# A change to a kernel

A Trainium2 kernel in Tile. Each change is traced through the code before it is run; then its result is given, and at the end why.

## The inputs

From the reference program:

~~~python
D_MODEL = 1024
BATCH = 1
SEQ = 256
DEPTH = 2
HEAD_DIM = 64
A_HEADS = 8
A_KV_HEADS = 2
A_GROUP = A_HEADS // A_KV_HEADS
A_WINDOW = 128
A_BLOCK = 128
A_BAND_BLOCKS = 3
B_HEADS = 8
GRID_W = 64
B_MAX_ROWS = 8
B_WIN_C = 16
B_QBLOCK_C = 16
B_KBAND_C = 32
FFN_HIDDEN = -(-8 * D_MODEL // (3 * 256)) * 256
ROPE_THETA = 10000.0
EPS = 1e-6
NEG = -1e30
A_Q_W = A_HEADS * HEAD_DIM
A_KV_W = A_KV_HEADS * HEAD_DIM
B_W = B_HEADS * HEAD_DIM
IN_WIDTHS = [A_Q_W, A_KV_W, A_KV_W, B_W, B_W, B_W, D_MODEL, D_MODEL]
IN_COLS = sum(IN_WIDTHS)
IN_SPLITS = np.cumsum(IN_WIDTHS)[:-1].tolist()
N_HEADS_A = 8
HEAD_DIM_A = 64
D_A = N_HEADS_A * HEAD_DIM_A
ATTN_PATTERNS = ((128, 1), (512, 4), (2048, 16))
ATTN_BLOCK = 128
NUM_BUCKETS = 32
MAX_DISTANCE = 2048
N_HEADS_M = 4
HEAD_DIM_M = 128
D_M = N_HEADS_M * HEAD_DIM_M
CONV_K = 4
MLSTM_CHUNK = 128
P_IN = 3 * D_A + 2 * D_M
D_FF = 2816
N_EXPERTS = 8
TOP_K = 2
D_FF_E = 3584
N_DENSE = (DEPTH + 1) // 2
N_MOE = DEPTH // 2
def setup_inputs(seed=0):
    out = dict(first_inputs(seed))
    for name, value in second_inputs(seed + 1).items():
        if name != "x":
            out[name + "_2"] = value
    return out
def setup_inputs(seed=0):
    import zlib
    import numpy as np
    out = dict(_drawn_inputs(seed))
    spreads = {}
    factors = {'attn_norm_g': 7.415,
     'q_norm_a': 8.0,
     'k_norm_a': 8.0,
     'sink_a': 8.0,
     'q_norm_b': 8.0,
     'k_norm_b': 8.0,
     'rel_bias_b': 2.836,
     'rel_bias_2': 3.507,
     'b_gate_2': 8.0,
     'conv_b_2': 8.0,
     'm_norm_g_2': 25.453,
     'router_b_2': 8.0}
    for name, (base, spread) in spreads.items():
        noise = np.random.default_rng([zlib.crc32(name.encode()), seed]).standard_normal(out[name].shape)
        drawn = base * np.exp(spread * noise) if base else spread * noise
        out[name] = __import__('jax').numpy.asarray(drawn.astype(out[name].dtype))
    for name, factor in factors.items():
        out[name] = (out[name] * factor).astype(out[name].dtype)
    return out
~~~

## The kernel

This version passes the check below. Parts that the changes do not touch are left out, as marked.

~~~python
import contextlib
import math
import numpy as np
import concourse.bass as bass
import concourse.tile as tile
from concourse import mybir
F32 = mybir.dt.float32
F32R = mybir.dt.float32r
I32 = mybir.dt.int32
AF = mybir.ActivationFunctionType
ALU = mybir.AluOpType
AX = mybir.AxisListType
S, D, NL, FF, FE, NE = 256, 1024, 2, 2816, 3584, 8
NEG = -1e30
ALPHA = (2.0 * NL) ** 0.25
TWO_PI = 2.0 * math.pi
MAGIC = 12582912.0
_BUFS = {
    "raw": 4, "wh": 5, "wl": 5, "s2": 24, "bc": 2, "tiny": 40, "mm": 4, "ax": 4,
    "gqb": 2, "hg": 2, "ropeg": 4, "taps": 2, "wif": 2, "bif": 2, "stats": 2, "rms": 4,
}
_AHEAD = 3
_WAIT = {"g": 2, "h": 3, "y": 2, "a": 0, "q": 4, "k": 3, "b": 2, "s0": 1, "s1": 1, "s2": 2, "s3": 2, "o": 1, "mix": 3, "u": 3, "x": 2, "n0": 2, "n1": 1}
_WAIT.update({f"m{i}": 1 for i in range(15)})
_WAIT.update({"q": 5, "s3": 3, "n0": 3, "m0": 0, "m2": 2})
_PAIRS = 3
# ... lines 27 to 33 stand in the diff
def _constants():
    p = np.arange(128)
    cols = {}
    cols["ident"] = np.eye(128)
    cols["inv"] = np.tile((10000.0 ** (-np.arange(32, dtype=np.float64) / 32))[None, :], (128, 1))
    key = np.arange(S)[None, :]
    far = np.where(np.abs(key[:, :128] + 128 - p[:, None]) <= 128, 0.0, NEG)
    cols["mask"] = np.concatenate([far.T, np.zeros((128, 128)), far], axis=1)
    low = p[None, :] <= p[:, None]
    cols["cmask"] = np.where(low, 0.0, NEG)
    cols["cmaskT"] = np.where(low.T, 0.0, NEG)
    cols["upper"] = (p[:, None] <= p[None, :]).astype(float)
# ... lines 46 to 51 stand in the diff
        cols[k] = v.astype(np.float32)
        _COLS[k] = (at, at + v.shape[1])
        at += v.shape[1]
    return np.ascontiguousarray(np.concatenate(list(cols.values()), axis=1))
_CST = _constants()
def _multiplicity():
    p = np.arange(128)[:, None]
    dist = np.concatenate([p - np.arange(128)[None, :], p + 128 - np.arange(256)[None, :]], axis=1)
    c = (
        ((dist >= 0) & (dist <= 128)).astype(int)
# ... lines 62 to 64 left out
    return np.where(c > 0, np.log(np.maximum(c, 1)), NEG).astype(np.float32)
# ... lines 66 to 79 left out
class Weights:
    def __init__(self):
        self.pieces, self.parts = [], []
        self.size = {}
    def add(self, blocks, w, e):
        name = "wpre" if e is None else "wexp"
        per, sub = 2048 // w, 1024 // w
        for i in range(0, len(blocks), per):
            part = blocks[i : i + per]
            n = len(part)
            key = (name, e)
            at = self.size.get(key, 0)
            self.size[key] = at + 128 * n * w
            for j in range(0, n, sub):
                self.parts.append((len(self.pieces), j, min(sub, n - j)))
            self.pieces.append((name, e, at, n, w, part))
class Stream:
    def __init__(self, k, order, e=None):
        self.k, self.order, self.e = k, order, e
        self.used = self.split = self.loaded = self.over = 0
        self.raw, self.ready = {}, {}
        self.to_pool = 0
        self.done, self.held, self.lead = -1, True, _AHEAD
        self.slots, last, used = [], {}, {}
        ring, many = ["raw"] * _BUFS["raw"], {"raw": _BUFS["raw"], "s2": _GROUPS}
# ... lines 105 to 111 stand in the diff
            ring.append(a)
            used[a] = used.get(a, -1) + 1
            slot = a, used[a] % many.get(a, 1)
            self.slots.append((a, last.get(slot, -1)))
            last[slot] = i
    def room(self, a, n, w):
        k = self.k
        if a == "raw":
            return [k.tl(k.ring, "raw", [128, n, w])], n
        if a == "bc":
            return [k.row(1024).rearrange("p (n w) -> p n w", w=w) for _ in range(2)], 1024 // w
        if a == "s2":
            return [k.s2(1, 512) for _ in range(n)], 1
        at = 2048 * int(a)
        return [k.wide[:, at : at + n * w].rearrange("p (n w) -> p n w", w=w)], n
    def load(self, upto):
        k = self.k
        while self.loaded < len(self.order.pieces) and (self.loaded < upto or self.slots[self.loaded][1] <= self.done):
            if self.held and self.slots[self.loaded][0] == "bc":
                return
            name, e, at, n, w, _ = self.order.pieces[self.loaded]
            size = 128 * n * w
            a = self.slots[self.loaded][0]
            if name == "wpre":
                src = k.io[name][at : at + size].rearrange("(p n c) -> p n c", p=128, n=n)
            else:
                e = self.e if e < 0 else e
                src = k.io[name][bass.ds(e, 1), at : at + size].rearrange("o (p n c) -> (o p) n c", p=128, n=n)
            tiles, per = self.room(a, n, w)
            for i, raw in enumerate(tiles):
# ... lines 142 to 144 left out
    def ahead(self, upto):
        k = self.k
        nc = k.nc
        parts = self.order.parts
        while self.split < min(upto, len(parts)):
            p, j, m = parts[self.split]
# ... lines 151 to 153 left out
            wh = k.tl(k.ring, "wh", [128, m, w], F32R)
            wl = k.tl(k.ring, "wl", [128, m, w], F32R)
            engine = nc.gpsimd if self.to_pool > 0 or e is not None and self.split % _EVERY == 0 else nc.vector
            self.to_pool -= 1
            step = min(m, per)
            for i in range(0, m, step):
# ... lines 160 to 162 left out
                engine.tensor_tensor(l, raw, h.bitcast(F32), op=ALU.subtract)
            self.ready[self.split] = [(wh[:, i], wl[:, i]) for i in range(m)]
            self.split += 1
            if self.split == len(parts) or parts[self.split][0] != p:
# ... lines 167 to 176 left out
class Transposed:
    def __init__(self, k, make):
        self.k, self.make = k, make
        self.tiles = None
        self.gens, self.r, self.rh = {}, [None, None], [None, None]
    def parts(self):
        if self.tiles is None:
            k = self.k
            self.tiles = [k.tl(k.keep, tag, [128, 8, S], F32R) for tag in ("xTh", "xTl")]
        return self.tiles
    def feed(self, t, n):
        self.gens[t, n] = None
        self.gens[t, n] = self.k.go(self.make(t, n, self))
    def cut(self, t, n, src):
        hi, lo = (a[:, 4 * n : 4 * n + 4, 128 * t : 128 * t + 128] for a in self.parts())
        self.k.split_T(lambda i: src[:, 128 * i : 128 * i + 128], 4, hi, lo)
    def all(self):
        self.k.finish(*self.gens.values())
    def __call__(self, t, k):
        self.k.finish(self.gens[t, k // 4])
        hi, lo = self.parts()
        return hi[:, k, 128 * t : 128 * t + 128], lo[:, k, 128 * t : 128 * t + 128]
class Kernel:
    def __init__(self, tc, io, upto="all", orders=None):
        self.tc, self.nc, self.io = tc, tc.nc, io
        self.upto = upto
        self.dry = orders is None
        self.orders = [Weights(), Weights()] if orders is None else orders
# ... lines 205 to 209 left out
    def tl(self, pool, tag, shape, dt=F32):
        self.uid += 1
        if self.dry:
            return _Nothing()
        return pool.tile(list(shape), dt, tag=tag, name=f"{tag}_{self.uid}", bufs=_BUFS.get(tag, 1))
    def s2(self, *shape, dt=F32):
        return self.tl(self.work, "s2", [128, *shape], dt)
    def row(self, *shape):
        return self.tl(self.work, "bc", [128, *shape])
    def tiny(self, *shape):
        return self.tl(self.small, "tiny", [128, *shape])
    def ax(self, *shape):
        return self.tl(self.psum, "ax", [128, *shape])
    def mm(self, *shape):
        return self.tl(self.psum, "mm", [128, *shape])
    def c(self, name):
        a, b = _COLS[name]
        return self.cst[:, a:b]
    def bcast_row(self, dst, src, queue=None):
        (queue or self.nc.gpsimd).dma_start(dst, src.partition_broadcast(128))
    def go(self, gen):
        self.side.append(gen)
        self.step(gen)
        return gen
# ... lines 234 to 242 left out
    def wait(self, name):
        for _ in range(_WAIT[name]):
# ... lines 245 to 255 left out
    def parts(self, n, w=512):
        sub = 1024 // w
        for j in range(0, n, sub):
            m = min(sub, n - j)
            yield j, ([(_Nothing(), _Nothing())] * m if self.dry else self.stream.next())
# ... lines 261 to 263 left out
    def mac(self, out, x, w, first, last):
        nc = self.nc
        (xh, xl), (wh, wl) = x, w
        nc.tensor.matmul(out, xh, wh, start=first, stop=False)
        nc.tensor.matmul(out, xh, wl, start=False, stop=False)
        nc.tensor.matmul(out, xl, wh, start=False, stop=last)
    def project(self, lhs, nk, cols, done, k0=0, w=512, outer=0):
        self.begin([(128 * (k0 + k), cols) for k in range(nk)], w)
        sub = 1024 // w
        out = [None, None]
        def part(t, j, blocks):
            if out[t] is None:
                out[t] = self.mm(w)
            for i, b in enumerate(blocks):
# ... lines 278 to 284 left out
        gen = self.parts(nk, w)
        for _ in range(inner):
# ... lines 287 to 290 left out
        rest = list(gen)
        for t in range(2):
            for j, blocks in rest:
# ... lines 294 to 296 left out
    def project_T(self, xT, arr, l, c0, done):
        nc = self.nc
        self.begin([(128 * k, [(arr, (l,), c0, 512)]) for k in range(8)])
        out = [self.mm(2, S) for _ in range(2)]
        xT.all()
        hi, lo = xT.parts()
        for j, blocks in self.parts(8):
            for c in range(4):
                o = out[c // 2][:, c % 2]
                z = slice(128 * c, 128 * c + 128)
                for i, (wh, wl) in enumerate(blocks):
                    k = j + i
                    kw = dict(skip_group_check=True)
# ... lines 310 to 324 left out
    def rstd(self, ss, shape, scale, eps):
        nc = self.nc
        r = self.tiny(*shape)
        nc.gpsimd.tensor_scalar(r, ss, scale, eps, op0=ALU.mult, op1=ALU.add)
        mh = self.mhalf
        nc.gpsimd.tensor_tensor(r, r, mh.to_broadcast([128, *shape]), op=ALU.pow)
        return r
    def split_T(self, src, n, hi, lo, scale=None):
        nc = self.nc
        ps = self.ax(n, 128)
        for i in range(n):
            nc.tensor.transpose(ps[:, i], src(i), self.c("ident"))
        if scale is None:
            nc.scalar.copy(hi, ps)
            nc.vector.tensor_tensor(lo, ps, hi.bitcast(F32), op=ALU.subtract)
        else:
            nc.scalar.activation(hi, ps, AF.Copy, scale=scale)
            nc.vector.scalar_tensor_tensor(lo, ps, scale, hi.bitcast(F32), op0=ALU.mult, op1=ALU.subtract)
    def to_T(self, src, n, dst):
        nc = self.nc
        ps = self.ax(n, 128)
# ... lines 346 to 352 left out
    def scaled(self, g):
        ss = [self.tiny(2) for _ in range(2)]
        def f(t, n, xT):
# ... lines 356 to 359 left out
            junk = self.wide[:, 5648:5904].bitcast(mybir.dt.bfloat16)
            nc.scalar.activation(junk, self.x[t][:, z], AF.Square, accum_out=ss[t][:, n : n + 1])
            if n:
                s = ss[t]
                r = self.tl(self.small, "rms", [128, 2])
                nc.gpsimd.tensor_tensor(s[:, 0:1], s[:, 0:1], s[:, 1:2], op=ALU.add)
                nc.gpsimd.tensor_scalar(s[:, 0:1], s[:, 0:1], 1.0 / D, 1e-6, op0=ALU.mult, op1=ALU.add)
                nc.gpsimd.tensor_tensor(r[:, 0:1], s[:, 0:1], self.mhalf, op=ALU.pow)
                nc.gpsimd.tensor_scalar(r[:, 1:2], r[:, 0:1], 0.5, None, op0=ALU.mult)
                xT.r[t], xT.rh[t] = r[:, 0:1], r[:, 1:2]
# ... lines 370 to 376 stand in the diff
            V = nc.vector
            x = self.x[t]
            V.bn_stats(st[t][:, n], x[:, 512 * n : 512 * n + 512])
            if n == 0:
                yield from self.until_set(xT.gens, (t, 1))
                yield from self.until(xT.gens[t, 1])
                return
            mv = self.tiny(2)
            V.bn_aggr(mv, st[t])
            r = self.rstd(mv[:, 1:2], (1,), 1.0, 1e-5)
            if t == 0 and not self.dry:
                self.stream.to_pool = _POOL
            Z = [slice(512 * i, 512 * i + 512) for i in range(2)]
            for z in Z:
                V.scalar_tensor_tensor(x[:, z], x[:, z], mv[:, 0:1], g[:, z], op0=ALU.subtract, op1=ALU.mult)
            for z in Z:
                V.scalar_tensor_tensor(x[:, z], x[:, z], r, b[:, z], op0=ALU.mult, op1=ALU.add)
# ... lines 394 to 401 stand in the diff
            yield
    def rope_tables(self):
        nc = self.nc
        pos = self.tiny(2)
        V = nc.gpsimd
        V.tensor_copy(pos, self.pos)
        ang, n, nh, nl, t0 = [self.s2(2, 32) for _ in range(5)]
        def less(a, v):
            V.tensor_scalar(t0, a, v, None, op0=ALU.mult)
            V.tensor_tensor(ang, ang, t0, op=ALU.subtract)
# ... lines 412 to 414 left out
        V.tensor_scalar(n, n, MAGIC, None, op0=ALU.subtract)
        V.tensor_scalar(nh, n, 1.0 / 4096, MAGIC, op0=ALU.mult, op1=ALU.add)
        V.tensor_scalar(nh, nh, MAGIC, 4096.0, op0=ALU.subtract, op1=ALU.mult)
        V.tensor_tensor(nl, n, nh, op=ALU.subtract)
        rest, parts = TWO_PI, []
        for _ in range(4):
            m, e = math.frexp(rest)
            v = math.ldexp(round(math.ldexp(m, 11)), e - 11)
            parts.append(v)
            rest -= v
        for v in parts[:3]:
            for part in (nh, nl):
                less(part, v)
        less(n, parts[3])
        V.tensor_scalar(n, ang, 1.0 / TWO_PI, MAGIC, op0=ALU.mult, op1=ALU.add)
        V.tensor_scalar(n, n, MAGIC, None, op0=ALU.subtract)
        for v in parts:
            less(n, v)
        for _ in range(5):
            yield
        nc.vector.tensor_scalar(ang, ang, 3.1415925, -3.1415925, op0=ALU.min, op1=ALU.max)
        cos = self.tl(self.small, "cos", [128, 2, 32])
        sin = self.tl(self.small, "sin", [128, 2, 32])
        nsin = self.tl(self.small, "nsin", [128, 2, 32])
# ... lines 439 to 445 left out
    def rope_gains(self, g, scale):
        V = self.nc.vector
        gc = self.tl(self.small, "ropeg", [128, 2, 64])
        gs = self.tl(self.small, "ropeg", [128, 2, 64])
        for half in range(2):
            a = slice(32 * half, 32 * half + 32)
            b = slice(32 - 32 * half, 64 - 32 * half)
            ga = g[:, None, a].to_broadcast([128, 2, 32])
            gb = g[:, None, b].to_broadcast([128, 2, 32])
# ... lines 455 to 457 left out
    def head_norm(self, ps, nh, scale):
# ... lines 459 to 461 left out
        ss = self.tiny(nh)
        nc.scalar.activation(q, v, AF.Square, scale=scale)
        nc.vector.reduce_sum(ss, q, axis=AX.X)
# ... lines 465 to 469 left out
        nc.vector.tensor_tensor(q, v, r[:, :, None].to_broadcast([128, nh, 64]), op=ALU.mult)
        return q
    def rope(self, qn, nh, gains, t, out):
        V = self.nc.vector
        gc, gs = gains
        sw = self.s2(nh, 64)
        V.tensor_tensor(
            sw.rearrange("p h (two d) -> p h two d", two=2),
            qn.rearrange("p h (two d) -> p h two d", two=2)[:, :, ::-1, :],
            gs[:, t].rearrange("p (two d) -> p two d", two=2)[:, None].to_broadcast([128, nh, 2, 32]),
            op=ALU.mult,
        )
        V.tensor_tensor(qn, qn, gc[:, t, None].to_broadcast([128, nh, 64]), op=ALU.mult)
        V.tensor_tensor(out, qn, sw, op=ALU.add)
    def softmax_pair(self, t, h0, q, k, v, bias, nk, sink, o):
        nc = self.nc
        V = nc.vector
        nt = nk // 128
        ps = self.ax(2, nk)
# ... lines 489 to 493 left out
        mx, nm, den = self.tiny(2), self.tiny(2), self.tiny(2)
        for i in range(2):
            h = h0 + 2 * i
            V.tensor_tensor_reduce(
                out=P[:, i], in0=ps[:, i], in1=bias(t, h), scale=1.0,
                scalar=sink[:, h : h + 1] if sink is not None else -3e38,
# ... lines 500 to 503 left out
        for i in range(2):
            nc.scalar.activation(P[:, i], P[:, i], AF.Exp, bias=nm[:, i : i + 1], accum_out=den[:, i : i + 1])
        if sink is not None:
            es = self.tiny(2)
            V.tensor_tensor(es, sink[:, h0 : h0 + 3 : 2], mx, op=ALU.subtract)
            nc.scalar.activation(es, es, AF.Exp)
            V.tensor_tensor(den, den, es, op=ALU.add)
        V.reciprocal(den, den)
# ... lines 512 to 522 left out
        V.tensor_tensor(o[:, h0 : h0 + 3 : 2], po, den[:, :, None].to_broadcast([128, 2, 64]), op=ALU.mult)
    def attention(self, deps, q, k, v, bias, nk, sink, y, beside=None):
# ... lines 525 to 528 left out
        o, left = {}, {0: 4, 1: 4}
        while jobs or live:
            for item in list(live):
# ... lines 532 to 534 left out
                except StopIteration:
                    live.remove(item)
                    left[t] -= 1
                    if left[t] == 0:
                        self.go(self.heads_out(o[t], y, t))
# ... lines 540 to 547 left out
        while len(y) < 2 or any(e is None for e in y.values()):
# ... lines 549 to 556 left out
    def ffn(self, xT, gate_up, down, first, nxt):
# ... lines 558 to 563 left out
        for seg in (6, 5):
            uT = {}
            def hidden(j, t, ps):
                u = self.s2(2, 256)
                if xT.r[t] is None:
# ... lines 569 to 578 left out
            def start(j):
                return lambda t, ps: gens.__setitem__((j, t), self.go(hidden(j, t, ps)))
            for j in range(done, done + seg):
                cols = [(ga, gi, g0 + 256 * j, 256), (ua, ui, u0 + 256 * j, 256)]
                self.project(xT, 8, cols, start(j), outer=4 if j == 0 else 0)
# ... lines 584 to 600 left out
    def branches(self, G, which, l):
        V = self.nc.vector
        for br, (wait, y, arr, side) in enumerate(which):
# ... lines 604 to 606 left out
            for n in range(2):
                def gated(t, ps):
# ... lines 609 to 611 left out
                    if br:
                        V.tensor_tensor(G[t][:, 512 * n : 512 * n + 512], G[t][:, 512 * n : 512 * n + 512], G[t][:, D + 512 * n : D + 512 * n + 512], op=ALU.add)
                        self.mixed[t, n] = self.go(self.mix(G, t, n))
# ... lines 615 to 624 left out
    def heads_g(self, l):
        hg = self.tl(self.small, "hg", [128, 264])
        self.bcast_row(hg, self.io["heads_g"][l])
        return hg
    def first_block(self, l, xT, nxt, heads):
        nc = self.nc
        V = nc.vector
        io = self.io
        x = self.x
        hg = heads
        bias = self.wide[:, 0:3072]
        nc.gpsimd.dma_start(bias, io["bias_b"][l])
# ... lines 637 to 639 left out
        gqb = self.tl(self.small, "gqb", [128, 64])
        G = [self.tl(self.keep, f"gate{t}", [128, 2 * D]) for t in range(2)]
# ... lines 642 to 670 left out
        later = lambda f: lambda t, ps: prep.append(self.go(f(t, ps)))
# ... lines 672 to 675 left out
        self.project(xT, 8, W(1792, 512), keep_v, outer=4)
        self.project(xT, 8, W(0, 512), later(prep_q))
        self.project(xT, 8, W(512, 256), later(prep_k), w=256)
# ... lines 679 to 714 left out
        self.bcast_row(g, io["ffn_g"][l])
        xT = Transposed(self, self.scaled(g))
# ... lines 717 to 723 left out
    def log_sigmoid(self, f, shape):
        nc = self.nc
        V = nc.vector
        e, z, q, p = [self.tiny(*shape) for _ in range(4)]
        V.tensor_scalar(e, f, -1.0, None, op0=ALU.mult)
        V.tensor_tensor(e, e, f, op=ALU.min)
        nc.scalar.activation(e, e, AF.Exp)
        yield
        V.tensor_scalar(z, e, 2.0, None, op0=ALU.add)
        V.reciprocal(z, z)
        V.tensor_tensor(z, z, e, op=ALU.mult)
        V.tensor_tensor(q, z, z, op=ALU.mult)
# ... lines 736 to 741 left out
        V.tensor_tensor(p, p, z, op=ALU.mult)
        V.tensor_scalar(e, f, 0.0, None, op0=ALU.min)
        V.tensor_tensor(e, e, p, op=ALU.subtract)
# ... lines 745 to 748 left out
        V = nc.vector
# ... lines 750 to 757 left out
        V.scalar_tensor_tensor(a, th, 1.0, a, op0=ALU.add, op1=ALU.mult)
        xx[h] = d
    def mlstm(self, l, deps, xx, thz, mg, bif, wif, out):
        nc = self.nc
        V, T = nc.vector, nc.tensor
        sc = 128.0 ** -0.5
        wm = []
        for i in range(3):
            w = self.s2(4, 128)
            nc.gpsimd.dma_start(w, self.io["w_m"][l, :, 4 * i : 4 * i + 4])
# ... lines 768 to 772 left out
        for h in range(4):
            ps = self.ax(2, S)
            T.matmul(ps[:, 0], wm[0][:, h], xcs[h], start=True, stop=True)
            T.matmul(ps[:, 1], wm[1][:, h], xcs[h], start=True, stop=True)
# ... lines 777 to 780 left out
        for h0 in range(0, 4, 2):
            ps, d = self.ax(2, S), self.s2(2, S)
            for h in range(2):
                T.matmul(ps[:, h], wm[2][:, h0 + h], xms[h0 + h], start=True, stop=True)
# ... lines 785 to 787 left out
        psg = self.ax(2, 8)
        for t in range(2):
            z = slice(128 * t, 128 * t + 128)
            for i in range(12):
                src = (qk[i % 4][:, 0], qk[i % 4][:, 1], vT[i % 4])[i // 4]
                T.matmul(psg[:, t], src[:, z], wif[:, i], start=i == 0, stop=i == 11)
        gi, gf = self.tiny(2, 4), self.tiny(2, 4)
        V.tensor_tensor(gi, psg[:, :, 0:4], bif[:, None, 0:4].to_broadcast([128, 2, 4]), op=ALU.add)
        V.tensor_tensor(gf, psg[:, :, 4:8], bif[:, None, 4:8].to_broadcast([128, 2, 4]), op=ALU.add)
        yield from self.wait("m3")
        vv = self.wide[:, 3072:5136].rearrange("p (n h d) -> p n h d", n=4, h=4)
        vx = []
        for t in range(2):
            ps = self.ax(4, 128)
            for h in range(4):
                T.matmul(ps[:, h], xms[h][:, 128 * t : 128 + 128 * t], wm[2][:, h], start=True, stop=True)
# ... lines 804 to 808 left out
        ps = self.ax(4, 128)
        for h in range(4):
            T.matmul(ps[:, h], xcs[h][:, 0:128], wm[1][:, h], start=True, stop=True)
        kt = self.s2(4, 128)
        nc.scalar.activation(kt, ps, AF.Copy, scale=0.5 * sc)
        lf = yield from self.log_sigmoid(gf, (2, 4))
        ps = self.ax(3, 4)
        for t in range(2):
            T.matmul(ps[:, t], self.c("upper"), lf[:, t], start=True, stop=True)
        T.matmul(ps[:, 2], self.c("ones"), lf[:, 0], start=True, stop=True)
        b, r, mp = self.tiny(3, 4), self.tiny(2, 4), self.tiny(2, 4)
        V.tensor_copy(b, ps)
        V.tensor_tensor(r, gi, b[:, 0:2], op=ALU.subtract)
# ... lines 822 to 824 left out
        for t in range(2):
            z = slice(128 * t, 128 * t + 128)
            mx = self.tiny(4)
            A, W = self.s2(4, 128), self.s2(4, 128)
            ps = self.ax(4, 128)
            for h in range(4):
                T.transpose(ps[:, h], r[:, t, h : h + 1].to_broadcast([128, 128]), self.c("ident"))
# ... lines 832 to 837 left out
            pss = self.ax(4, 128)
            for h in range(4):
                T.matmul(pss[:, h], qk[h][:, 1, z], qk[h][:, 0, z], start=True, stop=True)
            yield from self.wait("m7")
            for h in range(4):
                T.transpose(ps[:, h], mx[:, h : h + 1].to_broadcast([128, 128]), self.c("ident"))
            V.tensor_tensor(A, self.c("cmaskT")[:, None].to_broadcast([128, 4, 128]), ps, op=ALU.subtract)
            if t == 0:
                V.tensor_tensor(mp[:, 1], b[:, 2], ps[:, :, 127], op=ALU.add)
            for h in range(4):
                nc.scalar.activation(A[:, h], A[:, h], AF.Exp, bias=r[:, t, h : h + 1])
            em = self.tiny(4)
            V.tensor_tensor(em, b[:, t], mx, op=ALU.add)
            nc.scalar.activation(em, em, AF.Exp, scale=-1.0)
            if t:
                iw = self.tiny(4)
                V.tensor_tensor(iw, mp[:, 1], mx, op=ALU.subtract)
                nc.scalar.activation(iw, iw, AF.Exp)
# ... lines 856 to 859 left out
            for h0 in range(0, 4, 2):
                ps = self.ax(2, 129)
                for h in range(2):
                    T.matmul(ps[:, h], W[:, h0 + h], vx[t][:, h0 + h], start=True, stop=True)
                nc.scalar.copy(num[:, h0 : h0 + 2], ps)
            yield from self.wait("m10")
            if t == 0:
                V.tensor_tensor(kt, kt, A[:, :, 127:128].to_broadcast([128, 4, 128]), op=ALU.mult)
                yield from self.wait("m11")
                C = vv[:, 3]
                for h0 in range(0, 4, 2):
                    ps = self.ax(2, 129)
                    for h in range(2):
                        T.matmul(ps[:, h], kt[:, h0 + h], vx[0][:, h0 + h], start=True, stop=True)
                    nc.scalar.copy(C[:, h0 : h0 + 2], ps)
            else:
                for h0 in range(0, 4, 2):
                    ps = self.ax(2, 129)
                    for h in range(2):
                        T.matmul(ps[:, h], qk[h0 + h][:, 0, z], C[:, h0 + h], start=True, stop=True)
# ... lines 880 to 882 left out
            den = self.tiny(4)
# ... lines 884 to 886 left out
            V.reciprocal(den, den)
            y = self.s2(4, 128)
            mv, st = self.tiny(4, 2), self.tl(self.small, "stats", [128, 4, 6])
            V.tensor_tensor(y, num[:, :, 0:128], den[:, :, None].to_broadcast([128, 4, 128]), op=ALU.mult)
# ... lines 891 to 893 left out
            rs = self.rstd(mv[:, :, 1], (4,), 1.0, 1e-5)
            yield from self.wait("m13")
            for h in range(4):
                V.tensor_scalar(y[:, h], y[:, h], mv[:, h, 0:1], rs[:, h : h + 1], op0=ALU.subtract, op1=ALU.mult)
# ... lines 898 to 904 left out
    def ln_rows(self, l, i):
        g, b = self.row(D), self.row(D)
        self.bcast_row(g, self.io["ln_g"][l, i])
        self.bcast_row(b, self.io["ln_b"][l, i])
        return g, b
    def second_block(self, l, xT):
        nc, io = self.nc, self.io
        V = nc.vector
        x = self.x
        taps = self.tl(self.small, "taps", [128, 4, 5])
        nc.gpsimd.dma_start(taps, io["taps"][l])
        wif = self.tl(self.small, "wif", [128, 12, 8])
        nc.gpsimd.dma_start(wif, io["w_if"][l])
        bif = self.tl(self.small, "bif", [128, 8])
        self.bcast_row(bif, io["b_if"][l])
        mg = self.wide[:, 5136:5648]
        self.bcast_row(mg, io["m_g"][l])
        if l == 0:
            self.bias2 = self.wide[:, 0:3072].rearrange("p (a b) -> p a b", a=8)
            nc.gpsimd.dma_start(self.bias2, io["bias_d"])
            lc = self.s2(384)
            nc.gpsimd.dma_start(lc, io["lc"])
            nc.gpsimd.tensor_tensor(self.bias2, self.bias2, lc[:, None].to_broadcast([128, 8, 384]), op=ALU.add)
        bias = self.bias2
        G = [self.tl(self.keep, f"gate{t}", [128, 2 * D]) for t in range(2)]
        xx, thz, convs = {}, {}, []
        def conv(c, ps):
            for i in range(2):
                convs.append(self.go(self.conv(ps[:, i], taps[:, c + i], c + i, xx, None)))
# ... lines 934 to 939 left out
        M = self.go(self.mlstm(l, convs, xx, thz, mg, bif, wif, ym))
# ... lines 941 to 955 left out
        A = self.go(self.attention(
# ... lines 957 to 962 left out
        for n in range(2):
            bg = self.row(D)
            self.bcast_row(bg, io["b_gate"][l, n])
            for j in range(2):
                def gate(t, ps):
                    g = G[t][:, D * n + 512 * j : D * n + 512 * j + 512]
                    V.tensor_tensor(g, ps, bg[:, 512 * j : 512 * j + 512], op=ALU.add)
                    nc.scalar.activation(g, g, AF.Tanh, scale=0.5)
                self.project(xT, 8, [("w_gate_2", (l,), D * n + 512 * j, 512)], gate)
        if l % 2:
            self.load_router()
# ... lines 974 to 980 stand in the diff
                V.scalar_tensor_tensor(xs, xs, ALPHA, ps, op0=ALU.mult, op1=ALU.add)
                xT.feed(t, n)
            self.project(self.mixed_lhs, 8, [("w_o_2", (l,), 512 * n, 512)], add, outer=4 if n else 0)
        if l % 2 == 0:
            g, b = self.ln_rows(l, 1)
            nxt = Transposed(self, self.normed(g, b))
            self.ffn(xT, (("ffn_w13_2", (l // 2,), 0), ("ffn_w13_2", (l // 2,), FF)), ("ffn_w2_2", (l // 2,)), ALPHA, nxt)
            return nxt
        if self.upto == "pre":
            xT.all()
            for t in range(2):
                nc.sync.dma_start(io["out"][128 * t : 128 * t + 128], x[t])
            return
        self.last_norm(*self.moe(xT, l))
    def last_norm(self, g, b):
        nc = self.nc
        V = nc.vector
        st, mv, r, m = [], [], [], []
        for t in range(2):
            st.append(self.tiny(2, 6))
            mv.append(self.tiny(2))
# ... lines 1002 to 1005 left out
        for t in range(2):
            for n in range(2):
                z = slice(512 * n, 512 * n + 512)
                x = self.x[t][:, z]
                V.scalar_tensor_tensor(x, x, mv[t][:, 0:1], g[:, z], op0=ALU.subtract, op1=ALU.mult)
                V.scalar_tensor_tensor(x, x, r[t], b[:, z], op0=ALU.mult, op1=ALU.add)
            nc.sync.dma_start(self.io["out"][128 * t : 128 * t + 128], self.x[t])
    def load_router(self):
        nc, io = self.nc, self.io
        V = nc.vector
        rw = self.s2(8, 8)
        nc.gpsimd.dma_start(rw, io["router_w"])
# ... lines 1018 to 1047 stand in the diff
            v, at, oh = self.tiny(2), self.tiny(2), self.tiny(2, 8)
            V.reduce_max(v, L, axis=AX.X)
            V.tensor_tensor(oh, L, v[:, :, None].to_broadcast(bc), op=ALU.is_equal)
            V.tensor_tensor(oh, oh, rev, op=ALU.mult)
# ... lines 1052 to 1087 stand in the diff
        oh = self.s2(4, 128, dt=F32R)
        for t in range(2):
            V.tensor_scalar(oh[:, t], self.c("iota"), key[:, t], None, op0=ALU.is_equal)
        yield
        rows = []
        for n in range(2):
            ps = self.ax(512)
            z = slice(512 * n, 512 * n + 512)
            i = 0
            for t in range(2):
                for src in (self.xh, self.xl):
                    T.matmul(ps, oh[:, t], src[:, t, z], start=i == 0, stop=i == 3)
                    i += 1
            rows.append(self.s2(512))
            self.evac(rows[n], ps)
            yield
        ps = self.ax(2, 128)
        for t in range(2):
            T.transpose(ps[:, t], oh[:, t].bitcast(F32), self.c("ident"))
        nc.scalar.copy(oh[:, 2:4], ps)
        both = self.tl(self.keep, ("xTh", "xTl")[side], [128, 2, 8, 128], F32R)
        for n in range(2):
            yield from self.wait("g")
            z = slice(4 * n, 4 * n + 4)
            self.split_T(lambda i: rows[n][:, 128 * i : 128 * i + 128], 4, both[:, 0, z], both[:, 1, z])
        got += [oh, both[:, 0], both[:, 1]]
    def expert(self, e, got, gate, between):
        nc = self.nc
        V, T = nc.vector, nc.tensor
        gen, parts = got
        self.finish(gen)
        oh, xh, xl = (_Nothing(),) * 3 if self.dry else parts
# ... lines 1120 to 1128 left out
        def scatter(n, ps):
            yh, yl = self.s2(512, dt=F32R), self.s2(512, dt=F32R)
            nc.scalar.copy(yh, ps)
            V.tensor_tensor(yl, ps, yh.bitcast(F32), op=ALU.subtract)
            yield from self.wait("y")
            for t in range(2):
                ps = self.ax(512)
                T.matmul(ps, oh[:, 2 + t], yh, start=True, stop=False)
                T.matmul(ps, oh[:, 2 + t], yl, start=False, stop=True)
                xs = self.x[t][:, 512 * n : 512 * n + 512]
                V.scalar_tensor_tensor(xs, ps, gate[:, t], xs, op0=ALU.mult, op1=ALU.add)
# ... lines 1140 to 1142 left out
        for j in range(nj):
# ... lines 1144 to 1147 left out
            for k0, blocks in self.parts(8):
                for i, b in enumerate(blocks):
                    k = k0 + i
                    self.mac(ps, (xh[:, k], xl[:, k]), b, k == 0, k == 7)
                if k == 7:
                    gens[j] = self.go(hidden(j, ps))
# ... lines 1154 to 1156 left out
        for n in range(2):
            self.begin([(128 * k, [("exp_w2_2", (0,), 512 * n, 512)]) for k in range(nk)], e=e)
            ps = self.mm(512)
            for k0, blocks in self.parts(nk):
                for i, b in enumerate(blocks):
                    k = k0 + i
                    self.finish(gens[k // 2])
                    d = hT[k // 2]
                    self.mac(ps, (d[:, k % 2], d[:, 2 + k % 2]), b, k == 0, k == nk - 1)
                if k == nk - 1:
                    last = self.go(scatter(n, ps))
                self.tick()
                self.used()
        return nxt, last
    def moe(self, xT, l):
# ... lines 1172 to 1188 stand in the diff
        self.finish(last)
        n = nc.values_load(self.most[0:1, 0:1], min_val=0, max_val=S)
        with tc.If(n > 128):
            V.tensor_scalar(self.key, self.key, -128.0, None, op0=ALU.add)
            with tc.For_i(0, NE) as e, self.again(e):
                got = []
                gen = self.go(self.gather(col(self.key, 0), 0, got))
                _, last = self.expert(-1, (gen, got), col(self.gate, 0), lambda: None)
                self.finish(last)
                for a in (self.key, self.gate):
                    spare = self.tiny(2, 8)
# ... lines 1200 to 1204 left out
        before = self.order, self.stream
# ... lines 1206 to 1209 left out
    def run(self):
        nc, tc, io = self.nc, self.tc, self.io
        with tc.tile_pool(name="keep", bufs=1) as self.keep, tc.tile_pool(name="ring", bufs=1) as self.ring, \
             tc.tile_pool(name="work", bufs=1) as self.work, tc.tile_pool(name="small", bufs=1) as self.small, \
             tc.tile_pool(name="psum", bufs=4, space=bass.MemoryType.PSUM) as self.psum, tc.manual_schedule():
            self.pos = self.tl(self.small, "posi", [128, 2], I32)
            nc.gpsimd.dma_start(self.pos, io["pos"])
            heads = self.heads_g(0)
            self.x = [self.tl(self.keep, f"x{t}", [128, D]) for t in range(2)]
            self.wide = self.tl(self.work, "wide", [128, 6144])
            self.cst = self.tl(self.keep, "cst", [128, _CST.shape[1]])
            g = self.row(D)
            nc.sync.dma_start(self.x[0], io["x"][0:128])
            nc.sync.dma_start(self.cst[:, 0:160], io["cst"][:, 0:160])
            self.bcast_row(g, io["attn_g"][0], nc.sync)
            nc.sync.dma_start(self.x[1], io["x"][128:256])
            if not self.dry:
                self.stream.load(2)
            nc.sync.dma_start(self.cst[:, 160:], io["cst"][:, 160:])
            if not self.dry:
                self.stream.load(_BUFS["raw"])
            self.mhalf = self.tl(self.small, "mhalf", [128, 1])
            nc.gpsimd.memset(self.mhalf, -0.5)
            xT = Transposed(self, self.scaled(g))
# ... lines 1234 to 1237 left out
            self.tables = self.go(self.rope_tables())
            for l in range(NL):
                if l:
                    heads = self.heads_g(l)
                if l + 1 < NL:
                    g = self.row(D)
                    self.bcast_row(g, io["attn_g"][l + 1])
                    nxt = Transposed(self, self.scaled(g))
                else:
                    nxt = Transposed(self, self.plain)
                self.first_block(l, xT, nxt, heads)
                xT = nxt
                if self.upto == f"a{l}":
                    xT.all()
                    for t in range(2):
                        nc.sync.dma_start(io["out"][128 * t : 128 * t + 128], self.x[t])
# ... lines 1254 to 1257 left out
def _bias_b(rb):
    p = np.arange(128)
    rl, qc = p // 64, p % 64
    j = np.arange(6)[None, :, None]
    kc = np.arange(64)[None, None, :]
    dr = j + 5 - rl[:, None, None]
    dc = kc - qc[:, None, None] + 15
    cs = np.clip(qc - 8, 0, 48)[:, None, None]
    valid = (kc >= cs) & (kc < cs + 16) & (j >= 0)
    n = rb.shape[2] * rb.shape[3]
    at = np.where(valid, dr * rb.shape[3] + np.clip(dc, 0, 30), n)
    flat = np.concatenate([rb.reshape(2, 8, n), np.full((2, 8, 1), NEG, np.float32)], axis=2)
    got = flat[:, :, at]
    return np.ascontiguousarray(got.transpose(0, 2, 1, 3, 4)).reshape(2, 128, 8 * 6 * 64)
def _bias_d(rb):
    p = np.arange(128)[:, None]
    dist = np.concatenate([p - np.arange(128)[None, :], p + 128 - np.arange(256)[None, :]], axis=1)
    d = np.maximum(dist, 0)
    far = np.log(np.maximum(d, 16).astype(np.float32) / np.float32(16)) / np.float32(math.log(128)) * np.float32(16)
    bucket = np.where(d < 16, d, np.minimum(16 + far.astype(np.int32), 31))
    return rb[bucket].transpose(0, 2, 1)
def _small(inp):
    a = {}
    a["x"] = inp["x"].reshape(S, D)
    a["pos"] = inp["positions"].reshape(2, 128).T
    a["cst"] = _CST
    a["lc"] = _multiplicity()
    a["attn_g"] = inp["attn_norm_g"]
    a["ffn_g"] = inp["ffn_norm_g"]
    a["heads_g"] = np.concatenate([inp[k] for k in ("q_norm_a", "k_norm_a", "q_norm_b", "k_norm_b", "sink_a")], axis=1)
    a["bias_b"] = _bias_b(inp["rel_bias_b"])
    a["bias_d"] = _bias_d(inp["rel_bias_2"])
    a["taps"] = np.concatenate([inp["conv_w_2"], inp["conv_b_2"][:, None]], axis=1).reshape(2, 5, 4, 128).transpose(0, 3, 2, 1)
    w_m = np.concatenate([inp["w_qk_m_2"].reshape(2, 8, 128, 128), inp["w_v_m_2"]], axis=1)
    a["w_m"] = w_m.transpose(0, 2, 1, 3)
    a["w_if"] = inp["w_if_2"].reshape(2, 12, 128, 8).transpose(0, 2, 1, 3)
    a["b_if"] = inp["b_if_2"]
    a["m_g"] = inp["m_norm_g_2"]
# ... lines 1296 to 1302 stand in the diff
def _pack(out, order, inp, name, e):
    for n, at_e, at, nb, w, part in order.pieces:
        if (n, at_e) != (name, e):
            continue
        rows = []
        for k0, cols in part:
            rows.append(np.concatenate([inp[r[0]][r[1]][k0 : k0 + 128, r[2] : r[2] + r[3]] for r in cols], axis=1))
        block = np.concatenate(rows, axis=1)
        out[at : at + block.size] = block.reshape(-1)
def build(inp, upto="all"):
    import concourse.bacc as bacc
    nc = bacc.Bacc("TRN2", target_bir_lowering=False, num_devices=1)
    arrays = _small(inp)
    io = {k: nc.dram_tensor(f"in_{k}", v.shape, mybir.dt.from_np(v.dtype), kind="ExternalInput").ap() for k, v in arrays.items()}
    sizes = {"wpre": (sum(int(np.prod(inp[k].shape)) for k in _PRE),), "wexp": (NE, 3 * D * FE)}
    for k, shape in sizes.items():
        io[k] = nc.dram_tensor(f"in_{k}", shape, F32, kind="ExternalInput").ap()
    io["out"] = nc.dram_tensor("out_0_dram", (S, D), F32, kind="ExternalOutput").ap()
    dry = Kernel(_Nothing(), {k: _Nothing() for k in io}, upto)
    dry.run()
    with tile.TileContext(nc) as tc:
        Kernel(tc, io, upto, dry.orders).run()
    arrays["wpre"] = np.zeros(sizes["wpre"], np.float32)
    arrays["wexp"] = np.zeros(sizes["wexp"], np.float32)
    _pack(arrays["wpre"], dry.orders[0], inp, "wpre", None)
    for e in range(NE):
        _pack(arrays["wexp"][e], dry.orders[0], {n: inp[n][:, e] for n in ("exp_w13_2", "exp_w2_2")}, "wexp", 0)
    return nc, {f"in_{k}": v for k, v in arrays.items()}
def kernel(**inputs):
    from concourse.bass_utils import run_bass_kernel_spmd
    nc, arrays = build({k: np.asarray(v) for k, v in inputs.items()})
    r = run_bass_kernel_spmd(nc, [arrays], core_ids=[0])
    return r.results[0]["out_0_dram"].reshape(1, S, D)
~~~

## The check

Each version is built for the chip and then run in the instruction-level simulator with its race detector on. The run must end, and the outputs must be finite and agree with the reference within bounds. A version can fail by a data race, a semaphore race, a deadlock, NaN or inf, wrong values, a read of memory that it has not written, or a refusal by the build. The simulator fills memory that was never written with NaN and refuses most reads of bytes that still belong to an earlier tile. Tile gives a tile its slot at its first write; tiles of one tag take their slots in the order in which the code first writes them, while other ready work may be reordered; a deadlock over slots is found when the kernel is built.

## Change 1, to the kernel above

~~~diff
--- before.py
+++ after.py
@@ -27,7 +27,7 @@
 _BESIDE = 1
 _POOL = 2
 _EVERY = 10
-_EXTRA = ["0", "1", "2", "s2", "bc"]
+_EXTRA = ["0", "1", "2", "s2"]
 _LEAD = 4
 _GROUPS = 1
 _COLS = {}
@@ -46,6 +46,7 @@
     cols["supper"] = (p[:, None] < p[None, :]).astype(float)
     cols["ones"] = np.ones((128, 128))
     cols["iota"] = np.tile(p[None, :] + 1.0, (128, 1))
+    cols["fold"] = (p[:, None] % 8 == np.arange(8)[None, :]).astype(float)
     cols["rev8"] = np.tile((8.0 - np.arange(8))[None, :], (128, 1))
     at = 0
     for k, v in cols.items():
@@ -105,7 +106,7 @@
         wide = e is None
         for i, piece in enumerate(order.pieces):
             if wide and piece[0] == "wexp":
-                ring, wide = _EXTRA + ring, False
+                ring, wide = _EXTRA + ring + ["bc"], False
             if i == len(order.pieces) - 12:
                 ring = [a for a in ring if a != "bc"]
             a = ring.pop(0)
@@ -370,7 +371,7 @@
             yield from self.wait("x")
             xT.cut(t, n, xg)
         return f
-    def normed(self, g, b, also=None):
+    def normed(self, g, b, routed=False):
         st = [self.tiny(2, 6) for _ in range(2)]
         def f(t, n, xT):
             nc = self.nc
@@ -394,8 +395,11 @@
             for i in range(2):
                 yield from self.wait("n1" if i else "n0")
                 xT.cut(t, i, x[:, Z[i]])
-            if also is not None:
-                also(t)
+            if routed:
+                self.routed(t, xT)
+                if t:
+                    for t in range(2):
+                        self.split_x(t)
         return f
     def until_set(self, d, key):
         while key not in d:
@@ -974,7 +978,7 @@
         self.mixed, self.mixed_T = {}, {}
         self.branches(G, ((M, ym, "w_br_m_2", 1), (A, ya, "w_br_a_2", 0)), l)
         g, b = self.ln_rows(l, 0)
-        xT = Transposed(self, self.normed(g, b, None if l % 2 == 0 else self.split_x))
+        xT = Transposed(self, self.normed(g, b, l % 2 == 1))
         for n in range(2):
             def add(t, ps):
                 xs = x[t][:, 512 * n : 512 * n + 512]
@@ -1018,30 +1022,31 @@
         rs = self.tl(self.small, "r_w", [128, 8, 16], F32R)
         nc.scalar.copy(rs[:, :, 0:8], rw)
         V.tensor_tensor(rs[:, :, 8:16], rw, rs[:, :, 0:8].bitcast(F32), op=ALU.subtract)
-        rb = self.tl(self.small, "r_b", [128, 8])
-        self.bcast_row(rb, io["router_b"])
+        rb = self.tl(self.small, "r_b", [16, 1])
+        nc.gpsimd.dma_start(rb, io["router_b"])
         self.router = rs, rb
-    def split_x(self, t):
-        nc = self.nc
+        self.logits = self.ax(2, 8)
+    def routed(self, t, xT):
+        nc = self.nc
+        T = nc.tensor
+        rs, rb = self.router
+        ps = self.ax(128)
+        for k in range(8):
+            for i, a in enumerate(xT.parts()):
+                T.matmul(ps[0:16], rs[:, k], a[:, k, 128 * t : 128 * t + 128], start=k == i == 0, stop=k == 7 and i == 1)
+        both = self.s2(128)[0:16]
+        nc.vector.tensor_scalar(both, ps[0:16], rb, None, op0=ALU.add)
+        T.matmul(self.logits[:, t], both, self.c("fold")[0:16], start=t == 0, stop=True, skip_group_check=True)
         if t == 0:
             self.xh = self.tl(self.keep, "gate0", [128, 2, D], F32R)
             self.xl = self.tl(self.keep, "gate1", [128, 2, D], F32R)
+    def split_x(self, t):
+        nc = self.nc
         nc.scalar.copy(self.xh[:, t], self.x[t])
         nc.vector.tensor_tensor(self.xl[:, t], self.x[t], self.xh[:, t].bitcast(F32), op=ALU.subtract)
-    def route(self, xT):
-        nc, io = self.nc, self.io
+    def route(self):
+        nc = self.nc
         V, T = nc.vector, nc.tensor
-        x = self.x
-        rs, rb = self.router
-        L = self.tiny(2, 8)
-        for t in range(2):
-            ps = self.ax(16)
-            for k in range(8):
-                xh, xl = xT(t, k)
-                T.matmul(ps, xh, rs[:, k], start=k == 0, stop=False)
-                T.matmul(ps, xl, rs[:, k], start=False, stop=k == 7)
-            V.tensor_tensor(L[:, t], ps[:, 0:8], rb, op=ALU.add)
-            V.tensor_tensor(L[:, t], L[:, t], ps[:, 8:16], op=ALU.add)
         bc = [128, 2, 8]
         rev = self.c("rev8")[:, None].to_broadcast(bc)
         def top(L):
@@ -1052,36 +1057,41 @@
             V.reduce_max(at, oh, axis=AX.X)
             V.tensor_tensor(oh, oh, at[:, :, None].to_broadcast(bc), op=ALU.is_equal)
             return v, oh
-        v1, o1 = top(L)
-        V.scalar_tensor_tensor(L, o1, -3e38, L, op0=ALU.mult, op1=ALU.add)
-        v2, o2 = top(L)
-        e, w = self.tiny(2), self.tiny(2)
-        V.tensor_tensor(e, v2, v1, op=ALU.subtract)
-        nc.scalar.activation(e, e, AF.Exp)
-        V.tensor_scalar(w, e, 1.0, None, op0=ALU.add)
-        V.reciprocal(w, w)
-        V.tensor_tensor(e, e, w, op=ALU.mult)
         keep = lambda n: self.tl(self.small, n, [128, 2, 8])
         gate, sel, key = keep("r_gate"), keep("r_sel"), keep("r_key")
+        L = self.tiny(2, 8)
+        v1, o1 = top(self.logits)
+        V.scalar_tensor_tensor(L, o1, -3e38, self.logits, op0=ALU.mult, op1=ALU.add)
+        v2, o2 = top(L)
         V.tensor_tensor(sel, o1, o2, op=ALU.add)
-        V.tensor_tensor(o1, o1, w[:, :, None].to_broadcast(bc), op=ALU.mult)
-        V.tensor_tensor(o2, o2, e[:, :, None].to_broadcast(bc), op=ALU.mult)
-        V.tensor_tensor(gate, o1, o2, op=ALU.add)
         ps = self.ax(3, 8)
         T.matmul(ps[:, 0], self.c("supper"), sel[:, 0], start=True, stop=True)
         T.matmul(ps[:, 1], self.c("ones"), sel[:, 0], start=True, stop=False)
         T.matmul(ps[:, 1], self.c("supper"), sel[:, 1], start=False, stop=True)
         V.scalar_tensor_tensor(key, ps[:, 0:2], 1.0, sel, op0=ALU.add, op1=ALU.mult)
         self.gate, self.key = gate, key
-        ps = self.ax(8)
-        T.matmul(ps, self.c("ones"), sel[:, 0], start=True, stop=False)
-        T.matmul(ps, self.c("ones"), sel[:, 1], start=False, stop=True)
-        most = self.tiny(1)
-        V.reduce_max(most, ps, axis=AX.X)
         self.most = self.tl(self.small, "r_most", [128, 1], I32)
-        V.tensor_copy(self.most, most)
+        def rest():
+            for _ in range(8):
+                yield
+            e, w = self.tiny(2), self.tiny(2)
+            V.tensor_tensor(e, v2, v1, op=ALU.subtract)
+            nc.scalar.activation(e, e, AF.Exp)
+            V.tensor_scalar(w, e, 1.0, None, op0=ALU.add)
+            V.reciprocal(w, w)
+            V.tensor_tensor(e, e, w, op=ALU.mult)
+            V.tensor_tensor(o1, o1, w[:, :, None].to_broadcast(bc), op=ALU.mult)
+            V.tensor_tensor(o2, o2, e[:, :, None].to_broadcast(bc), op=ALU.mult)
+            V.tensor_tensor(gate, o1, o2, op=ALU.add)
+            ps = self.ax(8)
+            T.matmul(ps, self.c("ones"), sel[:, 0], start=True, stop=False)
+            T.matmul(ps, self.c("ones"), sel[:, 1], start=False, stop=True)
+            most = self.tiny(1)
+            V.reduce_max(most, ps, axis=AX.X)
+            V.tensor_copy(self.most, most)
         for t in range(2):
-            V.tensor_scalar(x[t], x[t], ALPHA, None, op0=ALU.mult)
+            nc.gpsimd.tensor_scalar(self.x[t], self.x[t], ALPHA, None, op0=ALU.mult)
+        return rest()
     def gather(self, key, side, got):
         nc = self.nc
         V, T = nc.vector, nc.tensor
@@ -1172,17 +1182,18 @@
         nc, tc = self.nc, self.tc
         V = nc.vector
         xT.all()
+        rest = self.route()
+        col = lambda a, e: a[:, :, e : e + 1]
+        def gather(e):
+            got = []
+            return self.go(self.gather(col(self.key, e), e % 2, got)), got
+        got = gather(0)
+        self.go(rest)
         if not self.dry:
             self.stream.held, self.stream.lead = False, _BUFS["wh"]
             self.stream.load(0)
             self.stream.ahead(self.stream.used + self.stream.lead)
             self.stream.lead = _LEAD
-        self.route(xT)
-        col = lambda a, e: a[:, :, e : e + 1]
-        def gather(e):
-            got = []
-            return self.go(self.gather(col(self.key, e), e % 2, got)), got
-        got = gather(0)
         for e in range(NE):
             got, last = self.expert(e, got, col(self.gate, e), lambda: gather(e + 1) if e + 1 < NE else None)
         rows = self.ln_rows(l, 1)
@@ -1296,7 +1307,7 @@
     a["b_gate"] = inp["b_gate_2"].reshape(2, 2, D)
     a["ln_g"], a["ln_b"] = inp["ln_g_2"], inp["ln_b_2"]
     a["router_w"] = inp["router_w_2"][0].reshape(8, 128, 8).transpose(1, 0, 2)
-    a["router_b"] = inp["router_b_2"][0]
+    a["router_b"] = np.concatenate([inp["router_b_2"][0], np.zeros(8, np.float32)])[:, None]
     return {k: np.ascontiguousarray(v) for k, v in a.items()}
 _PRE = ("w_in", "w_proj_a", "w_proj_b", "w_out", "w_gate", "w_up", "w_down",
         "w_in_2", "w_gate_2", "w_br_a_2", "w_br_m_2", "w_o_2", "ffn_w13_2", "ffn_w2_2")
~~~

### Trace

1. Hunks in order.
   - `_EXTRA` loses "bc". The Stream ring becomes `_EXTRA + ring + ["bc"]`, so "bc" moves from fifth to ninth place.
   - `cols["fold"]` adds 8 constant columns.
   - `normed` takes `routed`. It calls `self.routed(t, xT)` after both cuts, and on t=1 calls `split_x` for both halves.
   - `load_router`: `r_b` becomes [16,1], and `self.logits = self.ax(2, 8)` (tag "ax", PSUM) is created.
   - `routed` is new. It uses one ax tile, one s2 tile and the logits tile.
   - `split_x` keeps its two copies; the creation of `xh`/`xl` moves to `routed`.
   - `route` reads logits from PSUM and defers gate and most to `rest()`. The ALPHA scaling moves to gpsimd.
   - `moe` issues route, gather(0) and rest before releasing the stream.
   - `router_b` on the host becomes 16 values in a column.

2. Stream ring. There are 9 entries before and after: 0, 1, 2, s2, four raw, bc. Wexp pieces 0 to 3 keep their buffers, so loads into `wide` and s2 sit where they did. Pieces 4 to 7 now take raw under `self.slots[self.loaded][1] <= self.done`, each waiting for its predecessor. Piece 8 is "bc" and stops at `if self.held and ... == "bc": return`. Is a piece behind that stop demanded before `held` falls? Lead is `_AHEAD` = 3 parts. A wexp piece of w=512 has 4 blocks, hence 2 parts, so the demand reaches only the first two wexp pieces. "bc" takes both row slots, whose ln_rows tiles have their last readers inside `normed`, which `xT.all()` finishes first. `len - 12` still removes bc before the final `ln_rows`. No fault follows here.

3. Constants and space. "fold" is inserted after iota, so ident and inv remain columns 0:160 and the split DMA of cst still covers them first. The width is 128+32+384+4·128+128+128+8+8 = 1328 columns, 5312 bytes, 32 more than before. Printed tags in bytes: raw 32768, wh+wl 40960, s2 49152, bc 8192, wide 24576, x 8192, gates 16384, xTh+xTl 16384, cst 5312, making 201920. Small: tiny 2560 (at 64 bytes each), hg 2112, gqb 512, ropeg 2048, taps 192, wif 768, bif 64, stats 192, rms 128, cos/sin/nsin 768, r_w 512, others about 320, making 10176. The sum is 212096 against about 208 KiB. `r_b` falls from 32 bytes to at most 32 padded. Tags in omitted lines may use some of the rest; the printed growth is 32 bytes.

4. `routed`, first matmuls. Stationary `rs[:, k]` is [128,16] F32R, moving `a[:, k, 128*t:...]` is [128,128] F32R, and the output `ps[0:16]` is [16,128], 512 bytes in one bank. `start=k == i == 0` is true only for k=0, i=0; `stop` only for k=7, i=1. Sixteen matmuls accumulate hi and lo of x against hi and lo of the router. Both cuts of this t precede the call in program order, and they write every k of that half. Operands are written as F32R by `load_router` and `split_T`.

5. Bias and fold. `both = self.s2(128)[0:16]` is written on partitions 0 to 15 by VectorE from PSUM, with pointer scalar `rb` [16,1] filled by a DMA of shape (16,1). Host rows 8 to 15 are zero, so the bias enters once. The next matmul has K=16: `both` [16,128] against `fold[0:16]` [16,8]. Row p feeds expert p%8, so rows e and e+8 sum. Only written partitions are read. The result is [128 tokens, 8].

6. Does the second logits matmul, `start=t == 0` false for t=1, add onto stale PSUM? At t=0 the start flag clears the written bits of the whole 2 KiB bank in all four quadrants, and only columns 0 to 7 are then set. At t=1, columns 8 to 15 have clear bits and are overwritten, as the Trainium skill's PSUM page gives it. This needs t=0 first and no other tile in that bank. The tile holds its bank until `route` reads it. Order: t=0 is fed first by `add`, and the old `split_x` also made `xh` only on t==0, so t=1 first would already have failed there.

7. Does logits holding one of four ax banks cause a cycle? Its slot is taken at the t=0 fold matmul, not in `load_router`. After it come at most two cuts of t=1 and one `ps` of routed(1): four tiles in total, even if slots rotate strictly. Each of those is released by its own evacuation. The next ax, `self.ax(3, 8)` in `route`, comes after both `top` calls, the last readers of logits. A rotating slot is thus free then, and the mix transposes finish in the n=0 projection. No cycle is found.

8. `split_x` for both t runs at the end of t=1's generator. x[0] is normalised by then in program order, and the scaling by ALPHA comes later, in `route`. `xh`/`xl` reuse tags gate0 and gate1. G's last readers are the mix steps, before the add that feeds this generator. `for t in range(2)` reassigns f's parameter only after its last use.

9. `route` operands. `reduce_max`, `is_equal` and `scalar_tensor_tensor` each take one PSUM tensor, logits, with SBUF for the other, within the one-PSUM-input rule. GpSimd scales x in SBUF only. v1, o1, v2, o2 live on as four of 40 tiny slots.

10. Gate written late. Is `gate` read before `rest` writes it? `go` takes the first of 8 yields, so eight later steps reach the body. `scatter` is started at k=27 of the first w2 projection. That loop runs 14 parts with `self.tick()` at the end of each, giving 13 ticks before it, on top of those in the w13 loop and gather. `tick` is omitted, but with each tick advancing the side list, 13 ≥ 8 closes it. `most` is read much later, after eight experts and `self.finish(last)`.

11. Gather(0). `key` is written in `route` before gather is created. `both` reuses xTh/xTl, whose readers in `routed` all precede it. The stream's four s2 tiles plus gather's few stay far below 24.

12. Weighing. No printed line yields a fault. The riskiest access is the t=1 logits matmul without start, closed by the bank-wide clear at t=0 and the held bank. Next is the deferred gate, closed by the ticks of the w2 loop. The residual doubt is in omitted `tick`/`finish` and the small remaining SBUF. The forecast is a pass.

Verdict before the run: it passes the check (chance of passing: 86 in 100).

### Result

The version passed the check.

## Why change 1 passed

A near version was refused by the build:

~~~text
ValueError: Not enough space for pool "small" with 10.9375 kb per partition, max_allocated=0 in MemoryType.SB. There was 10.65625 kb per partition left
  Pool allocated at kernel.py:1224
  line 1344, in kernel: nc, arrays = build({k: np.asarray(v) for k, v in inputs.items()})
  line 1335, in build: Kernel(tc, io, upto, dry.orders).run()
  line 1223, in run: with tc.tile_pool(name="keep", bufs=1) as self.keep, tc.tile_pool(name="ring", bufs=1) as self.ring, \
~~~

From that version to this one:

~~~diff
--- before.py
+++ after.py
@@ -1035,5 +1035,5 @@
             for i, a in enumerate(xT.parts()):
                 T.matmul(ps[0:16], rs[:, k], a[:, k, 128 * t : 128 * t + 128], start=k == i == 0, stop=k == 7 and i == 1)
-        both = self.tl(self.small, f"r_l{t}", [16, 128])
+        both = self.s2(128)[0:16]
         nc.vector.tensor_scalar(both, ps[0:16], rb, None, op0=ALU.add)
         T.matmul(self.logits[:, t], both, self.c("fold")[0:16], start=t == 0, stop=True, skip_group_check=True)
~~~

The tightest place is SBUF. The change adds `cols["fold"]`, 32 bytes per partition, and needs a scratch row for the biased logits. `both = self.s2(128)[0:16]` takes that scratch from the s2 tag, whose 24 slots of 2048 bytes are already reserved, so it adds nothing.

The near version wrote `self.tl(self.small, f"r_l{t}", [16, 128])`. That makes two new tags, r_l0 and r_l1. Sixteen rows still cost their bytes on every partition: 128 × 4 = 512 each, 1024 together. Its message asks 10.9375 kb, which is 11200 bytes, against 10.65625 kb, which is 10912: 288 too many. Without the two tags the pool needs 10176 bytes and 736 remain. The reservation per tag is a language rule, and the message gives the limit.

On values, `start=t == 0` on the logits matmul is sound. By the Trainium skill's PSUM page the t=0 start clears the written bits of the whole bank in the quadrants written. The t=1 columns are then overwritten, and the t=0 columns keep their data.

The trace in hindsight. The forecast was right. Step 3 decides it: its small-pool sum of 10176 bytes equals the near version's 11200 less 1024, so the message confirms it. Its total leaves a margin of under 1 KiB against about 208 KiB; the message implies 736 bytes. It never tied the fit to `self.s2(128)`, although step 5 quotes that line. Step 6 closes the accumulation by the right rule. One clause of step 7 is false: the last reader of the logits is not a `top` call but the `scalar_tensor_tensor` between the two, since the second `top` reads `L` in SBUF. `self.ax(3, 8)` still comes after it, so the step's conclusion holds. Step 10 rested on the omitted `tick`, and its 13 ticks against eight steps recount correctly. Step 7 rested partly on unseen side work, and step 11's slot margin was an estimate. The pass settles those doubts, since a deadlock over slots is found when the kernel is built; a chip was not run.

To carry over. When a change adds small scratch tiles to a nearly full SBUF, add up the bytes per tag per partition, whatever the tile's row count, and check whether the scratch reuses an already reserved tag or opens new ones.
